# A change to a kernel

A Trainium2 kernel in raw Bass. Each change is traced through the code before it is run; then its result is given, and at the end why.

## The inputs

From the reference program:

~~~python
D_MODEL = 2048
BATCH = 1
SEQ = 256
DEPTH = 1
MEM_LEN = 256
MEM_HEADS = 4
MEM_HEAD_DIM = D_MODEL // MEM_HEADS
BLOCK_Q = 128
SB_HEADS = 8
SB_HEAD_DIM = D_MODEL // 16
SB_WIDTH = SB_HEADS * SB_HEAD_DIM
DIFF_HEADS = 8
DIFF_V_DIM = D_MODEL // 16
DIFF_QK_DIM = DIFF_V_DIM // 2
DIFF_Q_WIDTH = DIFF_HEADS * 2 * DIFF_QK_DIM
DIFF_WIDTH = DIFF_HEADS * DIFF_V_DIM
MIX_WIDTH = SB_WIDTH + DIFF_WIDTH
IN_SPLITS = (SB_WIDTH, SB_WIDTH, SB_WIDTH, DIFF_Q_WIDTH, DIFF_Q_WIDTH, DIFF_WIDTH)
IN_WIDTH = sum(IN_SPLITS)
ROPE_DIM = DIFF_QK_DIM // 4
ROPE_THETA = 500000.0
PEER_HEADS = 8
N_KEYS = 128
N_EXPERTS = N_KEYS * N_KEYS
PEER_TOPK = 16
PEER_QUERY_DIM = 256
PEER_HALF = PEER_QUERY_DIM // 2
PEER_TOKEN_BLOCK = 128
LN_EPS = 1e-5
RMS_EPS = 1e-6
DEEPNORM_ALPHA = (2 * DEPTH) ** 0.25
DEEPNORM_BETA = (8 * DEPTH) ** -0.25
kernel_name = "hybrid_stickbreak_diffattn_peer_deepnorm"
_drawn_inputs = setup_inputs
def setup_inputs(seed: int = 0) -> dict:
    key = jax.random.key(seed)
    ks = jax.random.split(key, 24)
    f32 = jnp.float32
    beta = DEEPNORM_BETA
    nrm = lambda k, shape: jax.random.normal(k, shape, dtype=f32)
    col_scale = jnp.concatenate([jnp.ones((2 * SB_WIDTH,), f32), beta * jnp.ones((SB_WIDTH,), f32),
                                 jnp.ones((2 * DIFF_Q_WIDTH,), f32), beta * jnp.ones((DIFF_WIDTH,), f32)])
    mkv_scale = jnp.concatenate([jnp.ones((D_MODEL,), f32), beta * jnp.ones((D_MODEL,), f32)])
    return {
        "x": nrm(ks[0], (BATCH, SEQ, D_MODEL)),
        "mem": nrm(ks[1], (BATCH, MEM_LEN, D_MODEL)),
        "w_in": nrm(ks[2], (DEPTH, D_MODEL, IN_WIDTH)) * (D_MODEL ** -0.5) * col_scale,
        "sb_norm_gain": 1.0 + 0.02 * nrm(ks[3], (DEPTH, SB_HEADS, SB_HEAD_DIM)),
        "df_lambda": 0.1 * nrm(ks[4], (DEPTH, 4, DIFF_QK_DIM)),
        "df_subln_gain": 1.0 + 0.02 * nrm(ks[5], (DEPTH, DIFF_V_DIM)),
        "w_o": nrm(ks[6], (DEPTH, MIX_WIDTH, D_MODEL)) * (MIX_WIDTH ** -0.5) * beta,
        "ln1_gain": 1.0 + 0.02 * nrm(ks[7], (DEPTH, D_MODEL)),
        "ln1_bias": 0.02 * nrm(ks[8], (DEPTH, D_MODEL)),
        "w_mq": nrm(ks[9], (DEPTH, D_MODEL, D_MODEL)) * (D_MODEL ** -0.5),
        "w_mkv": nrm(ks[10], (DEPTH, D_MODEL, 2 * D_MODEL)) * (D_MODEL ** -0.5) * mkv_scale,
        "w_mo": nrm(ks[11], (DEPTH, D_MODEL, D_MODEL)) * (D_MODEL ** -0.5) * beta,
        "ln2_gain": 1.0 + 0.02 * nrm(ks[12], (DEPTH, D_MODEL)),
        "ln2_bias": 0.02 * nrm(ks[13], (DEPTH, D_MODEL)),
        "w_pq": nrm(ks[14], (DEPTH, D_MODEL, PEER_HEADS * PEER_QUERY_DIM)) * (D_MODEL ** -0.5),
        "peer_sub_keys": nrm(ks[15], (DEPTH, 2, N_KEYS, PEER_HALF)) * (PEER_HALF ** -0.5),
        "peer_u": nrm(ks[16], (DEPTH, N_EXPERTS, D_MODEL)) * (D_MODEL ** -0.5),
        "peer_v": nrm(ks[17], (DEPTH, N_EXPERTS, D_MODEL)) * beta,
        "ln3_gain": 1.0 + 0.02 * nrm(ks[18], (DEPTH, D_MODEL)),
        "ln3_bias": 0.02 * nrm(ks[19], (DEPTH, D_MODEL)),
    }
def setup_inputs(seed=0):
    import zlib
    import numpy as np
    out = dict(_drawn_inputs(seed))
    spreads = {}
    factors = {'df_lambda': 3.234,
     'ln3_gain': 23.036,
     'ln3_bias': 23.541,
     'df_subln_gain': 2.676,
     'sb_norm_gain': 2.927}
    for name, (base, spread) in spreads.items():
        noise = np.random.default_rng([zlib.crc32(name.encode()), seed]).standard_normal(out[name].shape)
        drawn = base * np.exp(spread * noise) if base else spread * noise
        out[name] = __import__('jax').numpy.asarray(drawn.astype(out[name].dtype))
    for name, factor in factors.items():
        out[name] = (out[name] * factor).astype(out[name].dtype)
    return out
~~~

## The kernel

This version passes the check below. Parts that the changes do not touch are left out, as marked.

~~~python
import math
from collections import namedtuple
from contextlib import ExitStack
import concourse.bass as bass
from concourse import mybir
F32 = mybir.dt.float32
F32R = mybir.dt.float32r
U32 = mybir.dt.uint32
ALU = mybir.AluOpType
ACT = mybir.ActivationFunctionType
AX_X = mybir.AxisListType.X
P = 128
BANK = 512
# ... lines 14 to 19 left out
class Steps:
    def __init__(self, eng, sem):
        self.eng, self.sem, self.base, self.n = eng, sem, 0, 0
# ... lines 23 to 25 left out
    def wait(self, but=0):
        self.eng.wait_ge(self.sem, self.base + self.n - but)
    def enter(self, i, per):
        self.start, self.per = self.base + self.n, per
        self.base, self.n = self.start + i * per, 0
    def leave(self, times):
        assert self.n == self.per, (self.n, self.per)
        self.base, self.n = self.start + times * self.per, 0
def layer_program(nc, x, mem, w_in, sb_gain, df_lambda, df_gain, w_o, ln1_g, ln1_b, w_mq, w_mkv,
                  w_mo, ln2_g, ln2_b, w_pq, sub_keys, peer_u, peer_v, ln3_g, ln3_b, rope, out):
    D = x.shape[2]
    NT = x.shape[1] // P
    T = NT * P
    KB = D // P
    SK = 2
    NS = KB // SK
    NP = D // BANK
    SBH, DH = sb_gain.shape[1], sb_gain.shape[2]
    SBW = SBH * DH
    QD = df_lambda.shape[2]
    ROT = rope.shape[1] // 2
    PH = w_pq.shape[2] // (2 * P)
    NKEY = sub_keys.shape[2]
# ... lines 49 to 51 left out
    SB_SCALE, DF_SCALE, M_SCALE = DH ** -0.5, QD ** -0.5, (D // MH) ** -0.5
    assert (P, T, KB, NP) == (DH, 2 * P, 16, 4) and NKEY == P and PH == SBH == 8
    x_rows = x[0].rearrange("(t p) n -> p t n", p=P)
    mem_rows = mem[0].rearrange("(t p) n -> p t n", p=P)
# ... lines 56 to 62 stand in the diff
        def sb(name, cols, dt=F32):
            return ctx.enter_context(nc.sbuf_tensor(name, [P, cols], dt))
        def sem(name):
            return ctx.enter_context(nc.semaphore(name))
        RC = NT * D
        RAW, SPLIT = 8, 4
        SC = SK * BANK
        base = -(-nc.sbuf_base // 32) * 32
        TEMPS = 5632
# ... lines 72 to 76 left out
        HOME = {n: RING + s * RC for s, n in enumerate((2, 4, 6, 0, 1, 3, 5))}
        TA = RING + 7 * RC
        r0, r1, r2, r3, r4, r5, r6 = [at(f"region{n}", HOME[n], RC) for n in range(7)]
        p0, p1, p3, p4 = [at(f"parts{n}", HOME[n], RC, F32R) for n in (0, 1, 3, 4)]
        ring = at("weight_ring", 0, RING)
        ta = at("temps", TA, TEMPS)
# ... lines 83 to 87 left out
        before, neg_after, neg_ones = [masks[:, n * P:(n + 1) * P] for n in range(3)]
# ... lines 89 to 96 left out
        def mixed_rest(k):
            kind, b, hh = k // SBH, k % SBH // 2, k % 2
# ... lines 99 to 111 left out
        mem_in, mv, key_scores = rows(r6), rows(r6), rows(r6)
        def slots(r, n, first=0):
            return [r[:, (first + s) * SC:(first + s + 1) * SC] for s in range(n)]
        raw, w_hi, w_lo = slots(ring, RAW), slots(split_ring, SPLIT), slots(split_ring, SPLIT, SPLIT)
        UW = KB // 2 * P
        US = 3
# ... lines 118 to 138 stand in the diff
        u_hi = [at(f"u_hi{s}", HOME[5] + (2 * US + s) * UW, UW, F32R) for s in range(US)]
        xw = r0
# ... lines 141 to 147 stand in the diff
        e_hi, e_lo = [[ta_parts[:, 4096 + (2 * n + s) * T:4096 + (2 * n + s + 1) * T] for s in range(2)]
                      for n in range(2)]
        g_ring = [ta[:, 5120 + s * T:5120 + (s + 1) * T] for s in range(2)]
# ... lines 151 to 158 stand in the diff
            return [(slice((2 * q + n) * T, (2 * q + n + 1) * T), 2 * (q % 2) + n) for n in range(2)]
        ident = sb("ident", P)
        rope_cs = sb("rope_cs", NT * 2 * ROT)
        dfg = sb("dfg", DH)
        keysT = sb("keysT", 2 * NKEY)
        iota = sb("iota", TOPK)
        small = sb("small", 128)
        token = sb("token", NT * PH)
        idx_all = sbg[:, 0:NT * P].bitcast(U32)
# ... lines 168 to 174 stand in the diff
        k_st = ta[:, 0:512]
        df_st = ta[:, 512:1536].rearrange("p (t q c) -> p t q c", t=NT, q=2)
        ZC = 3 * P
        e_z = [ta[:, 1536 + n * ZC:1536 + (n + 1) * ZC] for n in range(2)]
        sp_z = [ta[:, 2304 + n * ZC:2304 + (n + 1) * ZC] for n in range(2)]
        sb_n = ta[:, 1536:2048].rearrange("p (b c) -> p b c", b=4)
# ... lines 181 to 191 left out
        def search_temps(r, c):
            def f(first, cols):
                return r[:, c + first:c + first + cols]
            ints = f(1216, 80).bitcast(U32)
            return Temps(sc=f(1296, 256), left=f(0, 256), cand=f(256, 256), cand_left=f(512, 256), hot=f(0, 512),
# ... lines 197 to 203 stand in the diff
        lam_s = small[:, 1:3]
        lam_e = small[:, 3:5]
# ... lines 206 to 219 left out
        pool_step, dve_step, act_step = sem("pool_step"), sem("dve_step"), sem("act_step")
# ... lines 221 to 234 left out
        z_landed, gb_landed = sem("z_landed"), sem("gb_landed")
# ... lines 236 to 241 left out
        spilled, x2_landed = sem("spilled"), sem("x2_landed")
# ... lines 243 to 245 left out
        u_landed = [sem(f"u_landed{s}") for s in range(US)]
        u_turned, u_hi_ready, u_lo_ready, u_used = sem("u_turned"), sem("u_hi_ready"), sem("u_lo_ready"), sem("u_used")
        gelu_ready = sem("gelu_ready")
        g_landed, e_scaled = [sem(f"g_landed{s}") for s in range(2)], sem("e_scaled")
# ... lines 250 to 258 stand in the diff
        PS = 2 * NS
        IN_PAIRS = w_in.shape[2] // (2 * BANK)
        MKV0 = IN_PAIRS
        WO0 = MKV0 + w_mkv.shape[2] // (2 * BANK)
# ... lines 263 to 271 left out
        def _(sp):
            def load_x(qs):
                for q in qs:
                    cols = slice(q * BANK, (q + 1) * BANK)
                    sp.dma_start(x_in[:, :, cols], x_rows[:, :, cols]).then_inc(x_landed[q], 16)
            def load_pair(w, i, pair, first=False):
                for j in range(PS):
                    if not (first and j < RAW):
                        sp.wait_ge(lo_ready, pair * PS + (j + 1 - RAW))
                    cols = w[0][:, bass.ds(i * 2 * BANK + (j // NS) * BANK, BANK)]
                    src = cols.rearrange("(s k p) n -> s p k n", s=NS, p=P)[j % NS]
                    dst = raw[j % RAW].rearrange("p (k n) -> p k n", k=SK)
                    sp.dma_start(dst, src).then_inc(w_landed[j % RAW], 16)
# ... lines 285 to 288 left out
            sp.dma_start(mem_in, mem_rows).then_inc(mem_landed, 16)
# ... lines 290 to 294 left out
            def load_query_weights(pair, js):
                rows_of = w_pq[0].rearrange("(m q k s) n -> m q s k n", m=2, q=4, k=KB // 2)
                for j in js:
                    sp.wait_ge(lo_ready, (PQ0 + pair) * PS + (j + 1 - RAW))
                    m, k = j % NS // 4, SK * (j % 4)
                    cols = slice((2 * pair + j // NS) * BANK, (2 * pair + j // NS + 1) * BANK)
                    for q in range(4):
                        dst = raw[j % RAW][32 * q:32 * q + 32, :].rearrange("p (k n) -> p k n", k=SK)
                        sp.dma_start(dst, rows_of[m][q][:, k:k + SK, cols]).then_inc(w_landed[j % RAW], 16)
            load_query_weights(0, range(12))
            sp.wait_ge(x_ready, 2 * NP)
            sp.dma_start(x2_dram, r5[:, :]).then_inc(spilled, 16)
            for c in range(8):
                dst = picked_dram.rearrange("t (c k s) -> t c k s", c=8, s=32)[:, c]
                sp.dma_start(dst, by_mixed(x2[P - PICKED:P, 1, :])[:, c // 4, :, c % 4]).then_inc(spilled, 16)
            load_query_weights(0, range(12, PS))
            load_query_weights(1, range(PS))
            def load_u(i, h, slot):
                src = peer_u[0][bass.ds(i * P, P), h * (D // 2):(h + 1) * (D // 2)]
                src = src.rearrange("(c r) (q x) -> q r c x", c=4, q=4)
                for q in range(4):
                    dst = u_raw[slot][32 * q:32 * q + 32, :].rearrange("p (c x) -> p c x", c=4)
                    sp.dma_start(dst, src[q]).then_inc(u_landed[slot], 16)
            sp.wait_ge(spilled, 16 * 9)
            sp.wait_ge(turned, 32)
            for u in range(US):
                load_u(u // 2, u % 2, u)
            for u in range(US, 8):
                sp.wait_ge(u_turned, u - US + 1)
                load_u(u // 2, u % 2, u % US)
            with sp.Fori(0, (UNITS - 8) // 6 - 0) as n:
                for k in range(6):
                    u = 8 + k
                    sp.wait_ge(u_turned, n * 6 + (u - US + 1))
                    load_u(n * 3 + u // 2, u % 2, u % US)
            for u in range(8 + (UNITS - 8) // 6 * 6, UNITS):
                sp.wait_ge(u_turned, u - US + 1)
                load_u(u // 2, u % 2, u % US)
            def load_gates(i, b):
                sp.dma_start(g_ring[b][:, 0:ET], gates_by_expert[bass.ds(i * P, P), 0:ET]).then_inc(g_landed[b], 16)
            def load_v(i, b, first=False):
# ... lines 336 to 351 stand in the diff
                    sp.wait_ge(e_scaled, i * 2 + (b - 1))
                    load_gates(i * 2 + b, b)
                    load_v(i * 2 + b, b)
            for n in range(2 * NT):
                t, cols = n // 2, slice(n % 2 * D // 2, (n % 2 + 1) * D // 2)
                sp.wait_ge(y_ready, n + 1)
                sp.dma_start(out_rows[:, t, cols], y_out[:, t, cols]).then_inc(y_stored, 16)
            sp.wait_ge(y_stored, 16 * 2 * NT)
        @block.tensor
        def _(pe):
# ... lines 362 to 369 left out
            def slices(kind, js, pair, acts, par, spare):
                b0 = 2 * par
                for j in js:
# ... lines 373 to 376 left out
                    for k in range(SK):
                        kk = j % NS * SK + k
                        a_hi, a_lo = acts[0][kk], acts[1][kk]
                        first, last = kk == 0, kk == KB - 1
# ... lines 381 to 560 left out
            def native_unit(i, h, slot, b):
                pe.wait_ge(u_turned, i * 2 + (h + 1))
                for k in range(KB // 2):
                    kk = h * (KB // 2) + k
# ... lines 565 to 572 stand in the diff
                    for n, (u, x) in enumerate(((u_hi[slot], x2T[0]), (u_hi[slot], x2T[1]), (u_lo[slot], x2T[0]))):
                        m = nc.tensor.matmul(ps[:, b, 0:ET], u[:, c], x[kk][:, 0:ET], start=kk == 0 and n == 0,
                                             stop=kk == KB - 1 and n == 2)
                m.then_inc(u_used, 1)
            def plain_block(i, b):
# ... lines 578 to 603 stand in the diff
                    m = nc.tensor.matmul(ps[:, 4 * t + q, :], e[:, c], v, start=first and n == 0, stop=False,
                                         skip_group_check=True)
                return m
            def last_block(i, b):
                pe.wait_ge(e_lo_ready, i + 1)
                for t in range(NT):
# ... lines 610 to 613 left out
                    m.then_inc(v_used, 2)
            def mix_block(i, b, first=False):
                for q in range(4):
                    if q == 0:
                        pe.wait_ge(e_lo_ready, i + 1)
                    if first and q == 0:
                        pe.wait_ge(pad_set, 1)
                    if first and q == 1:
                        pe.wait_ge(gelu_ready, NKEY + HELD)
# ... lines 623 to 625 left out
                    m.then_inc(v_used, 1)
            pe.wait_ge(gelu_ready, NKEY - 1 + HELD)
# ... lines 628 to 633 left out
            pe.wait_ge(fold_set, 5)
            pe.wait_ge(line_used, LINES)
# ... lines 636 to 640 left out
        def _(act):
# ... lines 642 to 644 left out
            act.dma_start(lam_in, df_lambda[0].rearrange("a d -> (a d)").partition_broadcast(P)).then_inc(small_landed, 16)
            act.dma_start(sbg[:, :], sb_gain[0].rearrange("h d -> (h d)").partition_broadcast(P)).then_inc(small_landed, 16)
            act.dma_start(dfg[:, :], df_gain[0].partition_broadcast(P)).then_inc(small_landed, 16)
# ... lines 648 to 702 left out
            def attention_body(b, kind):
# ... lines 704 to 728 left out
                dst, width = (r5, 2 * BANK) if kind == "cols" else (mv, BANK)
# ... lines 730 to 783 left out
            nc.scalar.activation(keysT[:, :], ps[:, 7, 0:2 * NKEY], ACT.Copy).then_inc(keysT_copied, 1)
            copy_turned_whole(p1, 24, [xw[:, g * 2 * T:(g + 1) * 2 * T] for g in range(8)])
            def copy_scores(n, tk, panels=NP):
                act.wait_ge(ks_copied, panels + CREDIT)
                nc.scalar.activation(tk.sc, r6[:, bass.ds(n * 2 * NKEY, 2 * NKEY)], ACT.Copy).then_inc(sc_ready, 1)
            def gate_exps(n, tk):
                act.wait_ge(top_ready, n + 1)
                nc.scalar.activation(tk.ntop, tk.top[:, 0:1], ACT.Copy, scale=-1.0).then_inc(ntop_ready, 1)
                act.wait_ge(ntop_ready, n + 1)
                nc.scalar.activation(tk.top, tk.top, ACT.Exp, bias=tk.ntop, accum_out=tk.gsum).then_inc(gexp_ready, 1)
            def gate_shares(n, tk):
                act.wait_ge(gexp_ready, n + 1)
                act.wait_ge(gsum_ready, n + 1)
                nc.scalar.activation(gate_all[:, bass.ds(n * TOPK, TOPK)], tk.top, ACT.Copy, scale=tk.gsum).then_inc(gate_ready, 1)
            for i in range(NP // 2):
# ... lines 799 to 808 left out
                if i == 0:
                    split_hi(PQ0, range(4, 11))
# ... lines 811 to 834 stand in the diff
                act.wait_ge(u_used, i * 2 + 2)
                nc.scalar.activation(E[:, bass.ds(i * ET, ET)], ps[:, b, 0:ET], ACT.Gelu).then_inc(gelu_ready, 1)
            def unit_hi(u, slot):
                act.wait_ge(u_turned, u + 1)
                nc.scalar.activation(u_hi[slot][:, :], u_t[slot][:, :], ACT.Copy).then_inc(u_hi_ready, 1)
            act.preload_act_table_set("gelu_and_others")
# ... lines 841 to 874 stand in the diff
                for b in range(3):
                    for h in range(2):
                        unit_hi(n * 6 + (done + 3 + 2 * b + h), (2 * b + h) % US)
                    take_hidden(n * 3 + (done // 2 + b), b)
            unit_hi(UNITS - 1, (UNITS - 1) % US)
            take_hidden(NKEY - 2, (NKEY - 2) % 3)
            def expert_parts(i, b, first=False):
                act.wait_ge(e_scaled, i + 1)
                if not first:
                    act.wait_ge(v_used, i * 4 - 4)
                nc.scalar.activation(e_hi[b][:, 0:ET], E[:, bass.ds(i * ET, ET)], ACT.Copy).then_inc(e_hi_ready, 1)
            def v_part(i, pair, b, q, first=False):
                if q % 2 == 0:
                    act.wait_ge(v_landed[2 * b + q // 2], pair * 16 + 16)
                if not first:
                    act.wait_ge(v_used, i * 4 + (q - 3))
# ... lines 891 to 898 left out
            act.wait_ge(u_turned, UNITS)
            v_part(0, 0, 0, 0, first=True)
            act.wait_ge(u_used, UNITS - 1)
            expert_parts(0, 0, True)
            v_part(0, 0, 0, 1, first=True)
            take_hidden(NKEY - 1, (NKEY - 1) % 3)
            expert_parts(1, 1, True)
            for q in range(2, 4):
                v_part(0, 0, 0, q, first=True)
            v_parts(0, 1)
# ... lines 909 to 915 stand in the diff
                    v_parts(pair, b)
            v_parts(NKEY // 2 - 1, 0)
            v_parts(NKEY // 2 - 1, 1, last=True)
        @block.gpsimd
        def _(pool):
# ... lines 921 to 948 left out
            def power(src, dst, nth):
                pool.wait_ge(ms_ready, nth)
                nc.gpsimd.tensor_tensor(dst, src, nhalf, ALU.pow).then_inc(rms_ready, 1)
# ... lines 952 to 956 left out
            def stage(b):
                nc.gpsimd.tensor_copy(k_st, r1[:, bass.ds(b * 2 * T + SBH * T, 2 * T)]).then_inc(k_staged, 1)
                src = df_qk.rearrange("p t (q c) -> p t q c", q=2)[:, :, :, bass.ds(b * 2 * P, 2 * P)]
# ... lines 960 to 974 left out
            for n, (g, b) in enumerate(((ln1_g, ln1_b), (ln2_g, ln2_b))):
                if n:
                    pool.wait_ge(x_ready, 4 * n)
                pool.dma_start(gain_b, g[0].partition_broadcast(P)).then_inc(gb_landed, 16)
                if n == 0:
                    pool.dma_start(bias_b, b[0].partition_broadcast(P)).then_inc(gb_landed, 16)
                else:
                    for c in range(8):
                        src = b[0].rearrange("(c k s) -> c k s", c=8, s=32)[c]
                        pool.dma_start(by_mixed(bias_b)[:, c // 4, :, c % 4], src.partition_broadcast(P)).then_inc(gb_landed, 16)
                pool.wait_ge(var_ready, n + 1)
                nc.gpsimd.tensor_tensor(rstd, veps, nhalf[:, 0:NT], ALU.pow).then_inc(rstd_ready, 1)
                for g in range(8):
# ... lines 988 to 990 left out
                    src = xw[:, g * 2 * T:(g + 1) * 2 * T] if n else whole[g % 4]
                    nc.gpsimd.tensor_tensor(lo, src, hi.bitcast(F32), ALU.subtract).then_inc(turned_lo_ready, 1)
# ... lines 993 to 998 left out
            pool.wait_ge(ks_ready, NP)
            pool.memset(fold, 0.0).then_inc(fold_set, 1)
# ... lines 1001 to 1007 stand in the diff
                pool.wait_ge(gate_ready, n + 1)
                if n:
                    pool.wait_ge(g_added, n * TOPK * 16)
                carry_wait()
                for j in range(n * TOPK, (n + 1) * TOPK):
# ... lines 1013 to 1046 stand in the diff
        @block.vector
        def _(dve):
            steps = Steps(dve, dve_step)
# ... lines 1050 to 1085 left out
            for t in range(NT):
                part = df_qk[:, t].rearrange("p (h c) -> p h c", c=QD)[:, :, 0:ROT]
# ... lines 1088 to 1188 left out
            def norm(z, dst, nth):
# ... lines 1190 to 1194 left out
                dve.wait_ge(gb_landed, (32, 32 + 16 + 128)[nth])
# ... lines 1196 to 1221 left out
            for h in range(MH):
# ... lines 1223 to 1225 left out
                nc.vector.tensor_scalar(nmx[:, 2 * h:2 * h + 2], mx[:, 2 * h:2 * h + 2], -M_SCALE, None,
                                        ALU.mult).then_inc(cmax_ready, 1)
# ... lines 1228 to 1240 left out
            def turn_unit(u, slot, nth, held=True):
                dve.wait_ge(u_landed[slot], nth * 64)
                if held:
# ... lines 1244 to 1251 stand in the diff
                both = [slice(s * NKEY, (s + 1) * NKEY) for s in range(2)]
                first = [slice(16 * s, 16 * s + 8) for s in range(2)]
                second = [slice(16 * s + 8, 16 * s + 16) for s in range(2)]
# ... lines 1255 to 1304 left out
                nc.vector.tensor_scalar(idx_all[:, bass.ds(n * TOPK, TOPK)], tk.idxf, float(T), token[:, bass.ds(n, 1)],
                                        ALU.mult, ALU.add).then_inc(idx_ready, 1)
            GROUPS = 13
            split_lo(PQ0, range(4, 13))
            for n in range(EARLY):
                def rest_between(k):
                    steps.wait()
# ... lines 1312 to 1318 stand in the diff
                turn_unit(u, u, 1, held=False)
            turned_at = (2, 4, 6, 9, 11, 13)
            for m in range(DENSE):
                def turn_between(k):
                    steps.wait()
                    if k in turned_at:
                        u = m * 6 + US + turned_at.index(k)
# ... lines 1326 to 1372 stand in the diff
                for q in range(4):
                    dve.wait_ge(v_hi_ready, i * 4 + (q + 1))
                    nc.vector.tensor_tensor(v_lo[q], v_raw[2 * b + q // 2][:, q % 2 * QTR:(q % 2 + 1) * QTR],
# ... lines 1376 to 1412 stand in the diff
                    dve.wait_ge(x2_landed, 256)
                chunk = [slice(q * BANK, (q + 1) * BANK) for q in range(NP)]
                for q in range(NP + 1):
                    if q < NP:
                        steps.did(nc.vector.scalar_tensor_tensor(out=y_out[:, t, chunk[q]], in0=x2_back[:, t, chunk[q]], scalar=ALPHA,
                                                                 in1=ps[:, 4 * t + q, :], op0=ALU.mult, op1=ALU.add))
# ... lines 1419 to 1423 left out
                nc.vector.tensor_scalar(veps[:, t:t + 1], mvar[:, t, 1:2], LN_EPS, None, ALU.add).then_inc(var_ready, 1)
                dve.wait_ge(gb_landed, 208)
# ... lines 1426 to 1430 left out
                for n, c in enumerate(halves_of):
                    steps.wait(but=1 - n)
                    nc.vector.scalar_tensor_tensor(out=y_out[:, t, c], in0=y_out[:, t, c], scalar=rstd[:, t:t + 1],
                                                   in1=bias3_b[:, c], op0=ALU.mult, op1=ALU.add).then_inc(y_ready, 1)
# ... lines 1435 to 1457 left out
~~~

## The check

Each version is built for the chip and then run in the instruction-level simulator with its race detector on. The run must end, and the outputs must be finite and agree with the reference within bounds. A version can fail by a data race, a semaphore race, a deadlock, NaN or inf, wrong values, a read of memory that it has not written, or a refusal by the build. The simulator fills memory that was never written with NaN and refuses most reads of bytes that still belong to an earlier tile.

## Change 1, to the kernel above

~~~diff
--- before.py
+++ after.py
@@ -56,7 +56,7 @@
     out_rows = out[0].rearrange("(t p) n -> p t n", p=P)
     gates_dram = nc.dram_tensor("gates_scratch", (P * P * T,), F32, kind="Internal").ap()
     x2_dram = nc.dram_tensor("x2_scratch", (P, NT * D), F32, kind="Internal").ap()
-    picked_dram = nc.dram_tensor("x2_picked_scratch", (32, D), F32, kind="Internal").ap()
+    picked_dram = nc.dram_tensor("x2_picked_scratch", (16, D), F32, kind="Internal").ap()
     gates_by_one = gates_dram.rearrange("(e one) -> e one", one=1)
     gates_by_expert = gates_dram.rearrange("(e t) -> e t", t=T)
     with ExitStack() as ctx:
@@ -118,21 +118,18 @@
         UNITS = 2 * NKEY
         SEARCHES = NT * PH
         EARLY, DENSE = 2, 2
-        SPREAD, MOVED = SEARCHES - EARLY - DENSE, 3
+        SPREAD = SEARCHES - EARLY - DENSE
         NATIVE = 6 * DENSE
         PER = 18
-        PLAIN = (3, 7)
-        PICKED = 32
+        PICKED = 16
+        GROUPED = P // PICKED
         ET = T - PICKED
         LINES = 2 * P * PICKED // P
-        dot_after = {6 + 2 * c: c for c in range(LINES // 2)}
-        ACTED = 72
-        add_after = {ACTED + 2 + c * 8 // 5: c for c in range(LINES // 2)}
-        def split_rank(y):
-            body, y = y // PER, y % PER
-            return body * (PER - 2 * len(PLAIN)) + y - 2 * sum(2 * b + 1 < y for b in PLAIN)
-        def is_split(y):
-            return y % PER // 2 not in PLAIN
+        LINE_FROM, SUM_FROM = 4, 54
+        ACTED = SUM_FROM - 6
+        def line_items(first, i):
+            n = (i - first) // 2 * 3 + (i - first) % 2 * 1
+            return [m for m in ((n,) if (i - first) % 2 == 0 else (n, n + 1)) if 0 <= m < LINES // 2 * 4]
         u_raw = [at(f"u_raw{s}", HOME[5] + s * UW, UW) for s in range(US)]
         u_t = [at(f"u_turned{s}", HOME[5] + (US + s) * UW, UW) for s in range(US)]
         u_lo = [at(f"u_lo{s}", HOME[5] + (US + s) * UW, UW, F32R) for s in range(US)]
@@ -141,7 +138,7 @@
         E = at("experts", 0, NKEY * ET)
         HALF, QTR = D // 2, D // 4
         r5_parts = at("parts5", HOME[5], RC, F32R)
-        v_raw = [r5[:, s * HALF:(s + 1) * HALF] for s in range(2)] + [r3[:, s * HALF:(s + 1) * HALF] for s in range(2)]
+        v_raw = [r5[:, s * HALF:(s + 1) * HALF] for s in range(2)] + [ta[:, s * HALF:(s + 1) * HALF] for s in range(2)]
         v_hi, v_lo = [[parts_at] + [r5_parts[:, 2 * HALF + n * QTR:2 * HALF + (n + 1) * QTR]] +
                       [p3[:, (4 + 2 * s + n) * QTR:(5 + 2 * s + n) * QTR] for s in range(2)]
                       for n, parts_at in enumerate((mask_parts[:, 0:QTR], sbg_parts[:, SBW - QTR:SBW]))]
@@ -151,8 +148,8 @@
         x2_back, y_out = rows(at("x2_back", 0, RC)), rows(at("y_out", RC, RC))
         ends = at("last_gain_bias", 2 * RC, 2 * D)
         gain3_b, bias3_b = ends[:, 0:D], ends[:, D:2 * D]
-        lines = [r0[:, s * D:(s + 1) * D] for s in range(2)] + [ta[:, s * D:(s + 1) * D] for s in range(2)]
-        x2_four, line_sum = r1[:, 0:D], r1[:, D:2 * D]
+        lines = [r0[:, D:2 * D], r3[:, 0:D], ta[:, D:2 * D]]
+        x2_lines, line_sum = r1[:, 0:D], r1[:, D:2 * D]
         def by_mixed(a):
             return a.rearrange("p (h k q s) -> p h k q s", h=2, q=4, s=32)
         def mixed_parts(q):
@@ -168,7 +165,8 @@
         gate_all = sbg[:, NT * P:2 * NT * P]
         fold, pick_of = keysT[:, 0:P], keysT[:, P:2 * P].bitcast(U32)
         line_of, line_gate = rope_cs[:, 0:PICKED].bitcast(U32), rope_cs[:, PICKED:2 * PICKED]
-        line_dot, line_act = dfg[:, 0:PICKED], dfg[:, PICKED:2 * PICKED]
+        line_quarter = dfg[:, 0:4 * PICKED]
+        line_dot, line_act = dfg[:, 4 * PICKED:5 * PICKED], dfg[:, 5 * PICKED:6 * PICKED]
         cos2 = rope_cs[:, :].rearrange("p (t c) -> p t c", t=NT)[:, :, 0:ROT]
         sin2 = rope_cs[:, :].rearrange("p (t c) -> p t c", t=NT)[:, :, ROT:2 * ROT]
         HR = ROT // 2
@@ -197,7 +195,7 @@
                          hot_v=f(512, 512), val=f(1024, 32), ixf=f(1056, 32), ijf=f(1088, 32), picked=f(1120, 32),
                          top=f(1152, 16), idxf=f(1168, 16), gsum=f(1184, 1), ntop=f(1185, 1), ix=ints[:, 0:32],
                          pos=ints[:, 32:48], ij=ints[:, 48:80])
-        tk_first, tk_last = search_temps(r4, 0), search_temps(r6, 4 * T)
+        tk = search_temps(ta, 2048)
         lam_in = ta[:, 0:4 * QD]
         lam_pr = ta[:, 4 * QD:5 * QD]
         neg_lam = small[:, 0:1]
@@ -250,9 +248,9 @@
         v_landed = [sem(f"v_landed{s}") for s in range(4)]
         e_hi_ready, e_lo_ready, v_hi_ready, v_lo_ready = sem("e_hi_ready"), sem("e_lo_ready"), sem("v_hi_ready"), sem("v_lo_ready")
         v_used = sem("v_used")
-        pick_ready, pick_landed, x2_four_landed = sem("pick_ready"), sem("pick_landed"), sem("x2_four_landed")
+        pick_ready, pick_landed, x2_lines_landed = sem("pick_ready"), sem("pick_landed"), sem("x2_lines_landed")
         fold_set, pad_set = sem("fold_set"), sem("pad_set")
-        line_landed = [sem(f"line_landed{s}") for s in range(4)]
+        line_landed = [sem(f"line_landed{s}") for s in range(3)]
         line_used, line_acted, line_weighed = sem("line_used"), sem("line_acted"), sem("line_weighed")
         waited, waited_dve = sem("waited"), sem("waited_dve")
         y_ready, y_stored = sem("y_ready"), sem("y_stored")
@@ -336,16 +334,14 @@
                 for n in range(2):
                     if first and b == 0:
                         sp.wait_ge(u_turned, UNITS - n)
-                    elif first:
-                        sp.wait_ge(u_used, UNITS)
-                    else:
+                    elif not first:
                         sp.wait_ge(v_lo_ready, i * 4 + (2 * n + 2 - 8))
                     sp.dma_start(v_raw[2 * b + n], peer_v[0][bass.ds(i * NKEY, NKEY), n * HALF:(n + 1) * HALF])\
                         .then_inc(v_landed[2 * b + n], 16)
             sp.wait_ge(g_added, NT * PH * TOPK * 16)
             for b in range(2):
                 load_gates(b, b)
-            for b in range(2):
+            for b in (1, 0):
                 load_v(b, b, first=True)
             with sp.Fori(1, NKEY // 2) as i:
                 for b in range(2):
@@ -565,8 +561,8 @@
                     m = nc.tensor.matmul(ps[:, b, 0:ET], u_t[slot][:, k * P:(k + 1) * P], xw[:, kk * T:kk * T + ET],
                                          start=kk == 0, stop=kk == KB - 1)
                 m.then_inc(u_used, 1)
-            def split_unit(rank, h, slot, b):
-                pe.wait_ge(u_lo_ready, rank + (h + 1))
+            def split_unit(i, h, slot, b):
+                pe.wait_ge(u_lo_ready, i * 2 + (h + 1 - NATIVE))
                 for k in range(KB // 2):
                     kk = h * (KB // 2) + k
                     c = slice(k * P, (k + 1) * P)
@@ -578,26 +574,22 @@
                 pe.wait_ge(gelu_ready, i + 1)
                 for h in range(2):
                     native_unit(i, h, (2 * b + h) % US, b)
-            def split_block(i, b, rank):
+            def split_block(i, b):
                 pe.wait_ge(gelu_ready, i + 1)
                 for h in range(2):
-                    split_unit(rank, h, (2 * b + h) % US, b)
+                    split_unit(i, h, (2 * b + h) % US, b)
             with pe.Fori(0, DENSE) as m:
                 for b in range(3):
                     plain_block(m * 3 + b, b)
             with pe.Fori(0, SPREAD) as m:
                 for b in range(PER // 2):
-                    i = m * (PER // 2) + (NATIVE // 2 + b)
-                    if b in PLAIN:
-                        plain_block(i, b % 3)
-                    else:
-                        split_block(i, b % 3, m * split_rank(PER) + split_rank(2 * b))
+                    split_block(m * (PER // 2) + (NATIVE // 2 + b), b % 3)
             done = NATIVE // 2 + SPREAD * PER // 2
             with pe.Fori(0, (NKEY - done) // 3) as m:
                 for b in range(3):
-                    split_block(m * 3 + (done + b), b, m * 6 + (split_rank(SPREAD * PER) + 2 * b))
+                    split_block(m * 3 + (done + b), b)
             for i in range(NKEY - (NKEY - done) % 3, NKEY):
-                split_block(i, i % 3, split_rank(SPREAD * PER) + 2 * (i - done))
+                split_block(i, i % 3)
             def products(t, q, b, first=False):
                 c = slice(t * P, (t + 1) * P)
                 for n, (e, v) in enumerate(((e_hi[b], v_hi[q]), (e_hi[b], v_lo[q]), (e_lo[b], v_hi[q]))):
@@ -811,24 +803,24 @@
                     take_queries(0)
                     split_hi(PQ0, [11])
                     take_scores(0)
-                    copy_scores(0, tk_first, 1)
+                    copy_scores(0, tk, 1)
                     split_hi(PQ0, range(12, 19))
                     take_queries(1)
                     split_hi(PQ0, [19])
                     take_scores(1)
-                    gate_exps(0, tk_first)
-                    copy_scores(1, tk_first, 1)
+                    gate_exps(0, tk)
+                    copy_scores(1, tk, 1)
                     split_hi(PQ0, range(20, 23))
-                    gate_shares(0, tk_first)
+                    gate_shares(0, tk)
                     split_hi(PQ0, [23])
                 else:
                     split_hi(PQ0 + i, range(8, 11))
                     take_queries(0)
                     split_hi(PQ0 + i, [11])
                     take_scores(0)
-                    gate_exps(1, tk_first)
+                    gate_exps(1, tk)
                     split_hi(PQ0 + i, range(12, 16))
-                    gate_shares(1, tk_first)
+                    gate_shares(1, tk)
                     take_queries(1)
                     take_scores(1)
             def take_hidden(i, b):
@@ -841,34 +833,27 @@
             for m in range(DENSE):
                 n = m + EARLY
                 last = m == DENSE - 1
-                copy_scores(n, tk_first)
+                copy_scores(n, tk)
                 for b in range(3):
                     take_hidden(m * 3 + b, b)
                     if b == 1:
-                        gate_exps(n, tk_first)
+                        gate_exps(n, tk)
                         if last:
                             for u in range(NATIVE, NATIVE + 2):
                                 unit_hi(u, u % US)
                 if last:
                     unit_hi(NATIVE + 2, (NATIVE + 2) % US)
-                gate_shares(n, tk_first)
-            def spread_search(m, tk):
-                n = m + (EARLY + DENSE)
-                copy_scores(n, tk)
+                gate_shares(n, tk)
+            act.preload_act_table_set("gelu_and_others")
+            with act.Fori(0, SPREAD) as m:
+                copy_scores(m + (EARLY + DENSE), tk)
                 for b in range(PER // 2):
                     for h in range(2):
-                        y = 3 + 2 * b + h
-                        if is_split(y):
-                            unit_hi(m * PER + (NATIVE + y), (2 * b + h) % US)
+                        unit_hi(m * PER + (NATIVE + 3 + 2 * b + h), (2 * b + h) % US)
                     take_hidden(m * (PER // 2) + (NATIVE // 2 + b), b % 3)
                     if b == 5:
-                        gate_exps(n, tk)
-                gate_shares(n, tk)
-            act.preload_act_table_set("gelu_and_others")
-            with act.Fori(0, SPREAD - MOVED) as m:
-                spread_search(m, tk_first)
-            with act.Fori(SPREAD - MOVED, SPREAD) as m:
-                spread_search(m, tk_last)
+                        gate_exps(m + (EARLY + DENSE), tk)
+                gate_shares(m + (EARLY + DENSE), tk)
             act.preload_act_table_set("gelu_and_others")
             done = NATIVE + SPREAD * PER
             with act.Fori(0, (UNITS - 4 - done) // 6) as n:
@@ -909,7 +894,7 @@
             with act.Fori(1, ACTED // 2) as pair:
                 for b in range(2):
                     v_parts(pair, b)
-            act.wait_ge(line_used, LINES // 2)
+            act.wait_ge(line_used, LINES // 2 + 1)
             nc.scalar.activation(line_act, line_dot, ACT.Gelu).then_inc(line_acted, 1)
             with act.Fori(ACTED // 2, NKEY // 2 - 1) as pair:
                 for b in range(2):
@@ -1001,7 +986,8 @@
             pool.wait_ge(fold_set, 1)
             for j in range(4):
                 d = slice(32 * j, 32 * j + 32)
-                nc.gpsimd.tensor_copy(fold[d, P - 32:P], ident[d, d]).then_inc(fold_set, 1)
+                nc.gpsimd.tensor_tensor(fold[d, P - 16:P], ident[d, 32 * j:32 * j + 16], ident[d, 32 * j + 16:32 * j + 32],
+                                        ALU.add).then_inc(fold_set, 1)
             pool.wait_ge(fold_set, 5)
             for n in range(NT * PH):
                 pool.wait_ge(idx_ready, n + 1)
@@ -1013,34 +999,34 @@
                     pool.indirect_dma_start(gates_by_one, bass.IndirectOffsetOnAxis(ap=idx_all[:, j:j + 1], axis=0),
                                             gate_all[:, j:j + 1], None, compute_op=ALU.add).then_inc(g_added, 16)
             pool.wait_ge(pick_ready, 1)
-            for j in range(4):
-                to, of = slice(32 * j, 32 * j + 32), slice(P - PICKED, P)
-                pool.dma_start(line_of[to], pick_of[of, 32 * j:32 * j + 32]).then_inc(pick_landed, 16)
-                pool.dma_start(line_gate[to], gate_all[of, P + 32 * j:P + 32 * j + 32]).then_inc(pick_landed, 16)
+            for j in range(GROUPED):
+                to, of = slice(PICKED * j, PICKED * j + PICKED), slice(P - PICKED, P)
+                pool.dma_start(line_of[to], pick_of[of, 16 * j:16 * j + 16]).then_inc(pick_landed, 16)
+                pool.dma_start(line_gate[to], gate_all[of, P + 16 * j:P + 16 * j + 16]).then_inc(pick_landed, 16)
             pool.wait_ge(u_used, UNITS - 1)
             for e in e_hi + e_lo:
                 m = pool.memset(e[:, ET:T].bitcast(F32), 0.0)
             m.then_inc(pad_set, 1)
-            pool.wait_ge(u_used, UNITS)
-            for j in range(4):
-                pool.dma_start(x2_four[32 * j:32 * j + 32, :], picked_dram).then_inc(x2_four_landed, 16)
-            pool.wait_ge(pick_landed, 128)
+            pool.wait_ge(v_used, 4)
+            for j in range(GROUPED):
+                pool.dma_start(x2_lines[PICKED * j:PICKED * j + PICKED, :], picked_dram).then_inc(x2_lines_landed, 16)
+            pool.wait_ge(pick_landed, 2 * GROUPED * 16)
             for c in range(LINES):
-                if c >= 4:
-                    pool.wait_ge(line_used, c - 3)
+                if c >= 3:
+                    pool.wait_ge(line_used, c - 2 + int(c - 3 >= LINES // 2))
                 carry_wait()
                 k = c % PICKED
-                pool.indirect_dma_start(lines[c % 4], None, (peer_u if c < PICKED else peer_v)[0],
-                                        bass.IndirectOffsetOnAxis(ap=line_of[:, k:k + 1], axis=0)).then_inc(line_landed[c % 4], 16)
-                if c == LINES // 2 + 12:
-                    pool.wait_ge(e_lo_ready, 64)
-                    pool.dma_start(gain3_b, ln3_g[0].partition_broadcast(P)).then_inc(gb_landed, 16)
-                    pool.dma_start(bias3_b, ln3_b[0].partition_broadcast(P)).then_inc(gb_landed, 16)
-                if LINES // 2 + 12 <= c < LINES // 2 + 28:
-                    t, q = divmod(c - LINES // 2 - 12, 8)
-                    src = by_mixed(x2_dram[:, t * D:(t + 1) * D])[:, q // 4, :, q % 4]
-                    dst = x2_back[:, t, q * T:(q + 1) * T].rearrange("p (k s) -> p k s", s=32)
-                    pool.dma_start(dst, src).then_inc(x2_landed, 16)
+                pool.indirect_dma_start(lines[c % 3], None, (peer_u if c < PICKED else peer_v)[0],
+                                        bass.IndirectOffsetOnAxis(ap=line_of[:, k:k + 1], axis=0)).then_inc(line_landed[c % 3], 16)
+            pool.wait_ge(e_lo_ready, NKEY - 32)
+            pool.dma_start(gain3_b, ln3_g[0].partition_broadcast(P)).then_inc(gb_landed, 16)
+            pool.dma_start(bias3_b, ln3_b[0].partition_broadcast(P)).then_inc(gb_landed, 16)
+            for n in range(16):
+                t, q = divmod(n, 8)
+                pool.wait_ge(e_lo_ready, NKEY - 31 + n)
+                src = by_mixed(x2_dram[:, t * D:(t + 1) * D])[:, q // 4, :, q % 4]
+                dst = x2_back[:, t, q * T:(q + 1) * T].rearrange("p (k s) -> p k s", s=32)
+                pool.dma_start(dst, src).then_inc(x2_landed, 16)
             for t in range(NT):
                 pool.wait_ge(var_ready, 3 + t)
                 nc.gpsimd.tensor_tensor(rstd[:, t:t + 1], veps[:, t:t + 1], nhalf[:, 0:1], ALU.pow).then_inc(rstd_ready, 1)
@@ -1244,8 +1230,8 @@
                     dve.wait_ge(u_used, u - (US - 1))
                 nc.vector.transpose(u_t[slot][:, :].rearrange("p (k c r) -> p c k r", k=KB // 2, c=4),
                                     u_raw[slot][:, :].rearrange("p (c k s) -> p c k s", c=4, k=KB // 2)).then_inc(u_turned, 1)
-            def unit_lo(rank, slot):
-                dve.wait_ge(u_hi_ready, rank + 1)
+            def unit_lo(u, slot):
+                dve.wait_ge(u_hi_ready, u - (NATIVE - 1))
                 nc.vector.tensor_tensor(u_lo[slot][:, :], u_t[slot][:, :], u_hi[slot][:, :].bitcast(F32),
                                         ALU.subtract).then_inc(u_lo_ready, 1)
             def search(n, tk, gap):
@@ -1312,7 +1298,7 @@
                     if k % 2 == 1:
                         split_lo(PQ0, [13 + 8 * n + k // 2])
                 dve.wait_ge(sc_ready, n + 1)
-                search(n, tk_first, rest_between)
+                search(n, tk, rest_between)
                 split_lo(PQ0, [20 + 8 * n])
             split_lo(PQ0, range(13 + 8 * EARLY, 2 * PS))
             for u in range(US):
@@ -1326,47 +1312,41 @@
                         turn_unit(u, u % US, u // US + 1)
                     elif m == DENSE - 1 and k in (12, 14):
                         u = NATIVE + (k - 12) // 2
-                        unit_lo(u - NATIVE, u % US)
+                        unit_lo(u, u % US)
                 dve.wait_ge(sc_ready, m + (EARLY + 1))
-                search(m + EARLY, tk_first, turn_between)
+                search(m + EARLY, tk, turn_between)
             def turn_and_lo(k, m, order=lambda: None):
                 u = NATIVE + US + k
-                split = is_split(k + 2)
-                if not split:
-                    order()
                 turn_unit(m * PER + u, u % US, m * (PER // US) + (u // US + 1))
-                if split:
-                    order()
-                    unit_lo(m * split_rank(PER) + split_rank(k + 2), (u - 1) % US)
+                order()
+                unit_lo(m * PER + (u - 1), (u - 1) % US)
             def spread_search(m, tk):
                 for k in range(PER - 15):
                     turn_and_lo(k, m)
                 turn_and_lo(PER - 15, m, lambda: dve.wait_ge(sc_ready, m + (EARLY + DENSE + 1)))
                 search(m + (EARLY + DENSE), tk, lambda k: turn_and_lo(PER - 15 + k, m, steps.wait))
-            for first, end, tk in ((0, SPREAD - MOVED, tk_first), (SPREAD - MOVED, SPREAD, tk_last)):
-                with dve.Fori(first, end) as m:
-                    steps.enter(m - first if first else m, GROUPS)
-                    spread_search(m, tk)
-                steps.leave(end - first)
+            with dve.Fori(0, SPREAD) as m:
+                steps.enter(m, GROUPS)
+                spread_search(m, tk)
+            steps.leave(SPREAD)
             dve.wait_ge(idx_ready, SEARCHES)
-            nc.vector.tensor_scalar(pick_of[P - PICKED:P, :], idx_all[P - PICKED:P, P:2 * P], 8, None,
+            nc.vector.tensor_scalar(pick_of[P - 32:P, :], idx_all[P - 32:P, P:2 * P], 8, None,
                                     ALU.logical_shift_right).then_inc(pick_ready, 1)
             done = NATIVE + SPREAD * PER
-            ranked = split_rank(SPREAD * PER)
             with dve.Fori(0, (UNITS - 4 - done) // 6) as n:
                 for k in range(6):
                     u = done + US + k
                     turn_unit(n * 6 + u, u % US, n * 2 + (u // US + 1))
-                    unit_lo(n * 6 + (ranked + US + k - 1), (u - 1) % US)
+                    unit_lo(n * 6 + (u - 1), (u - 1) % US)
             u = UNITS - 1
             turn_unit(u, u % US, u // US + 1)
-            unit_lo(ranked + u - 1 - done, (u - 1) % US)
-            unit_lo(ranked + u - done, u % US)
+            unit_lo(u - 1, (u - 1) % US)
+            unit_lo(u, u % US)
             def scale(i, b):
                 dve.wait_ge(g_landed[b], i // 2 * 16 + 16 if isinstance(i, int) else i * 8 + (16 - 8 * b))
                 now = E[:, bass.ds(i * ET, ET)]
                 nc.vector.tensor_tensor(now, now, g_ring[b][:, 0:ET], ALU.mult).then_inc(e_scaled, 1)
-            def rests(i, b, last=False):
+            def rests(i, b, between=lambda q: None, last=False):
                 dve.wait_ge(e_hi_ready, i + 1)
                 nc.vector.tensor_tensor(e_lo[b][:, 0:ET], E[:, bass.ds(i * ET, ET)], e_hi[b][:, 0:ET].bitcast(F32), ALU.subtract)\
                     .then_inc(e_lo_ready, 1)
@@ -1376,37 +1356,54 @@
                                             v_hi[q].bitcast(F32), ALU.subtract).then_inc(v_lo_ready, 1)
                     if q == 0 and not last:
                         scale(i + 1, 1 - b)
+                    between(q)
             dve.wait_ge(gelu_ready, 1 + HELD)
             scale(0, 0)
             dve.wait_ge(gelu_ready, NKEY - 1 + HELD)
-            def line_here(c):
-                dve.wait_ge(line_landed[c % 4], c // 4 * 16 + 16)
-            def dot_line(c):
+            def dot_quarter(n):
+                c, q = divmod(n, 4)
+                if n == 0:
+                    dve.wait_ge(x2_lines_landed, GROUPED * 16)
+                if q == 0:
+                    dve.wait_ge(line_landed[c % 3], c // 3 * 16 + 16)
+                part = slice(q * BANK, (q + 1) * BANK)
+                m = nc.vector.tensor_tensor_reduce(lines[c % 3][:, part], lines[c % 3][:, part], x2_lines[:, part],
+                                                   1.0, 0.0, ALU.mult, ALU.add, line_quarter[:, n:n + 1])
+                if q == 3:
+                    m.then_inc(line_used, 1)
+            def add_quarter(n):
+                c, q = divmod(n, 4)
+                slot = (LINES // 2 + c) % 3
+                if q == 0:
+                    dve.wait_ge(line_landed[slot], (LINES // 2 + c) // 3 * 16 + 16)
+                    if c == 0:
+                        dve.wait_ge(line_weighed, 1)
+                    else:
+                        dve.wait_ge(line_used, LINES // 2 + 1 + c)
+                part = slice(q * BANK, (q + 1) * BANK)
                 if c == 0:
-                    dve.wait_ge(x2_four_landed, 64)
-                line_here(c)
-                nc.vector.tensor_tensor_reduce(lines[c % 4], lines[c % 4], x2_four, 1.0, 0.0, ALU.mult, ALU.add,
-                                               line_dot[:, c:c + 1]).then_inc(line_used, 1)
-            def add_line(c):
-                line_here(LINES // 2 + c)
-                if c == 0:
-                    dve.wait_ge(line_weighed, 1)
-                    m = nc.vector.tensor_scalar(line_sum, lines[c % 4], line_dot[:, c:c + 1], None, ALU.mult)
+                    m = nc.vector.tensor_scalar(line_sum[:, part], lines[slot][:, part], line_dot[:, 0:1], None, ALU.mult)
                 else:
-                    dve.wait_ge(line_used, LINES // 2 + c)
-                    m = nc.vector.scalar_tensor_tensor(out=line_sum, in0=lines[c % 4], scalar=line_dot[:, c:c + 1],
-                                                       in1=line_sum, op0=ALU.mult, op1=ALU.add)
-                m.then_inc(line_used, 1)
+                    m = nc.vector.scalar_tensor_tensor(out=line_sum[:, part], in0=lines[slot][:, part],
+                                                       scalar=line_dot[:, c:c + 1], in1=line_sum[:, part],
+                                                       op0=ALU.mult, op1=ALU.add)
+                if q == 3:
+                    m.then_inc(line_used, 1)
             for i in range(NKEY):
-                rests(i, i % 2, last=i == NKEY - 1)
-                if i in dot_after:
-                    dot_line(dot_after[i])
-                if i == ACTED + 1:
+                def line_work(q):
+                    for first, work in ((LINE_FROM, dot_quarter), (SUM_FROM, add_quarter)):
+                        for k, n in enumerate(line_items(first, i) if i >= first else ()):
+                            if q == 1 + 2 * k:
+                                work(n)
+                rests(i, i % 2, line_work, last=i == NKEY - 1)
+                if i == ACTED - 2:
+                    dve.wait_ge(line_used, LINES // 2)
+                    nc.vector.tensor_reduce(line_dot, line_quarter.rearrange("p (c q) -> p c q", q=4), AX_X,
+                                            ALU.add).then_inc(line_used, 1)
+                if i == ACTED + 2:
                     dve.wait_ge(line_acted, 1)
-                    dve.wait_ge(pick_landed, 128)
+                    dve.wait_ge(pick_landed, 2 * GROUPED * 16)
                     nc.vector.tensor_tensor(line_dot, line_act, line_gate, ALU.mult).then_inc(line_weighed, 1)
-                if i in add_after:
-                    add_line(add_after[i])
             for t in range(NT):
                 dve.wait_ge(v_used, NKEY * 4 - 2 + 2 * t)
                 if t == 0:
~~~

### Trace

1. The diff in order.
 - `picked_dram` goes from 32 rows to 16.
 - `SPREAD` loses `MOVED`; `PLAIN`, `split_rank` and `is_split` go. `PICKED` = 16, `GROUPED` = 8, `ET` = 240, `LINES` = 32, `ACTED` = 48. `line_items` replaces the two dictionaries.
 - `v_raw[2:4]` move from r3 to `ta[:, 0:2048]`.
 - `lines` becomes three slots: r0 upper half, r3 lower half, `ta[:, 2048:4096]`. `x2_four` becomes `x2_lines`.
 - `line_quarter`, `line_dot` and `line_act` go into `dfg`.
 - `tk_first`/`tk_last` (r4, r6) become one `tk = search_temps(ta, 2048)`.
 - Semaphores: `x2_lines_landed`, and three `line_landed`.
 - SP `load_v`: the first load for b = 1 loses its wait on `u_used`, and the order becomes (1, 0).
 - PE: every block after `DENSE` is split, with new `u_lo_ready` counts.
 - ACT: one spread loop with `unit_hi` for every unit in it, and a `line_used` wait on `LINES // 2 + 1` in place of `LINES // 2`.
 - Pool: fold by addition, picks in 8 groups, line loop over 3 slots, late loads gated by `e_lo_ready`.
 - DVE: unit counts, `pick_of` on 32 partitions, quartered line work, one new reduce.

2. Column map. `RC` = 2*2048 = 4096. `HOME` order (2, 4, 6, 0, 1, 3, 5) gives `HOME[5]` = RING + 24576 and `TA` = RING + 28672 = `HOME[5]` + 4096. The definition of RING is left out, but the distance between r5 and `ta` does not need it.

3. `E` grows to 128*240 = 30720 columns from 0. It was 28672, which equals `HOME[0]` if RING is 16384 (8 raw and 8 split slots of 1024). On that reading it now covers r0's first 2048 columns. Is `xw` still read when those are written? Column 28672 falls at i = 119. `native_unit` reads `xw` only in `plain_block`, now i = 0..5, so they are dead. The upper half of r0, for `lines[0]`, starts exactly at 30720. Clear.

4. Scores in r6 (24576 up) against `E`: i = 102 is the first to reach them. The last `copy_scores` (n = 15) is at the head of the body with i = 105..113. The body before it writes i = 102..104, up to r6 column 624, which holds scores n = 0..2, already copied. DVE searches them only after `sc_ready`, and ACT waits for `top_ready` of each search in `gate_exps`, so ACT knows these copies complete before it overwrites them. Clear.

5. Where do the unit buffers lie? `UW` = 8*128 = 1024 and `US` = 3. `u_t[s]` is at `HOME[5] + (US + s) * UW`: offsets 3072, 4096, 5120. From 4096 on this is `ta`, so `u_t[1]` = `ta[0:1024]` and `u_t[2]` = `ta[1024:2048]`, with `u_lo` in the same bytes. `u_hi[s]` is at `HOME[5] + (2 * US + s) * UW`: 6144, 7168, 8192, which is `ta[2048:3072]`, `ta[3072:4096]`, `ta[4096:5120]`. The unchanged code agrees: `e_hi` starts at `ta` column 4096 and waits for `u_used` 255, the last use of slot 2 (unit 254).

6. Does the new `tk` meet these? `search_temps(ta, 2048)` puts `left` at 2048, `cand` at 2304, `hot` at 2048..2560, `hot_v` at 2560..3072, `val` at 3072, `top` at 3200, `gsum` at 3232 and `sc` at 3344..3600. The first 1024 columns are exactly `u_hi[0]`; the rest lies in `u_hi[1]`. The searches and the split units run interleaved by design, so both are live at once.

7. By hand at the last DENSE trip (m = 1, n = 3). ACT runs `gate_exps(3, tk)`, which puts the exponentials in `tk.top` (`ta` 3200..3216). It then runs `unit_hi(12, 0)`, writing `ta[2048:3072]`, and `unit_hi(13, 1)`, writing `ta[3072:4096]`. Then comes `gate_shares`, which reads `tk.top` and `tk.gsum`, now weights of unit 13.
 On DVE, `search(3, tk, turn_between)` is still running. It does `turn_unit` at k = 11 and 13 and `unit_lo` at k = 12 and 14. ACT's `unit_hi(13)` waits only for `u_turned` 14, and DVE waits for `u_hi_ready` 2 only at k = 14. DVE search work around k = 13 on `tk` has no wait against that ACT write.

8. Spread trip m = 0: `copy_scores(4, tk)` writes `ta[3344:3600]`, inside `u_hi[1]`. It waits for `ks_copied`, a count from the query phase. PE's `split_unit` for unit 13 reads `u_hi[1]`, and that `copy_scores` has no wait on `u_used` for it. During the same search ACT's `unit_hi` fills slots 0, 1, 2 again and again, each waiting only for `u_turned`. ACT and DVE, and ACT and PE, touch the same SBUF bytes unordered. Most search lines are left out, but `tk.sc`, `tk.top` and `u_hi` are all printed.

9. The moved `v_raw`. For b = 1 and `first`, `elif not first` leaves no wait. SP has waited only for `g_added` 4096, which follows `idx_ready` 16, raised at the end of the sixteenth search. After the spread loop DVE still turns units from 12 + 216 + 3 = 231 on into `u_t` slots 0..2, and PE reads `u_lo` there to unit 255. The load of expert rows 128..255 into `ta[0:2048]` is issued first, before the `u_turned` 256 wait of b = 0. Nothing orders this DMA with `turn_unit`, `unit_lo` or PE: a second race.

10. Line counts. Items 0..63 run from i = 4 to i = 46 (item 63 at the even step 46), before the reduce at `ACTED - 2` = 46. `line_used` goes 16, then 17, and ACT's wait for 17 stands before pair 24. Pool at c = 19 waits for 17 + 1 = 18, reached by the first `add_quarter` line. For c = 16 the wait is 14. No cycle.

11. Widths and operands. `line_act` ends at 96 of `dfg`'s 128 columns. The fold addition on Pool has both SBUF inputs in one quadrant and no PSUM. `pick_of[96:128]` starts on a quadrant. `x2_lines` in r1 is loaded after `v_used` 4, behind all units on PE. `unit_lo(12)` waits for `u_hi_ready` 1, and PE for i = 6, h = 0 waits for `u_lo_ready` 1. All agree.

12. Weighing. Semaphore counts and sizes hold. The `tk` over `u_hi` overlap is met first, at the end of the dense phase, with no ordering between ACT's `unit_hi` and DVE's search. The unguarded `load_v` is a second race later. The overlap also spoils the gates, but an output comparison comes after the run, and the race detector acts within it. The forecast is a failure by a data race in `ta`.

Verdict before the run: it fails with a data race (chance of passing: 3 in 100).

### Result

The version failed with a data race.

~~~text
RaceCondition: Single-core race (core 0)
WRITE(temps_61) without proper synchronization with prior op WRITE(u_hi0_77) which is Activation instruction #543, but this WRITE is only synchronized with Activation instructions through #538.
Prior Instruction I-8334 : ACT Activation wait:S[u_turned]>=13 out=[dt.float32r@u_hi0_77_set:[[1024, 128], [1, 1024]]] in=[dt.float32@u_turned0_71_set:[[1024, 128], [1, 1024]], 0, 1, 0] func=ActivationFunctionType.Copy  update:S[u_hi_ready]++1
Current Instruction I-11245 : DVE TensorTensor wait:S[dve_step]>=167 out=[dt.float32@temps_61_set+2048:[[5632, 128], [1, 512]]] in=[dt.float32@temps_61_set+3136:[[5632, 128], [1, 32], [0, 16]], dt.float32@iota_set:[[16, 128], [0, 32], [1, 16]]] op=AluOpType.is_equal  update:S[dve_step]++1
~~~

## Trying a fix

Steps 6 and 7 already found it: `temps_61` from column 2048 is `tk.hot`, and `u_hi0_77` is `u_hi[0]` in the same bytes. DVE #11245 overwrites what ACT #543 wrote under `u_turned` >= 13; DVE is ordered only behind ACT #538. Separate bytes are needed, and step 9's load needs a guard.

~~~diff
--- before.py
+++ after.py
@@ -196,5 +196,5 @@
                          top=f(1152, 16), idxf=f(1168, 16), gsum=f(1184, 1), ntop=f(1185, 1), ix=ints[:, 0:32],
                          pos=ints[:, 32:48], ij=ints[:, 48:80])
-        tk = search_temps(ta, 2048)
+        tk, tk_spread = search_temps(r4, 0), search_temps(r0, D)
         lam_in = ta[:, 0:4 * QD]
         lam_pr = ta[:, 4 * QD:5 * QD]
@@ -335,5 +335,7 @@
                     if first and b == 0:
                         sp.wait_ge(u_turned, UNITS - n)
-                    elif not first:
+                    elif first:
+                        sp.wait_ge(u_used, UNITS - 1)
+                    else:
                         sp.wait_ge(v_lo_ready, i * 4 + (2 * n + 2 - 8))
                     sp.dma_start(v_raw[2 * b + n], peer_v[0][bass.ds(i * NKEY, NKEY), n * HALF:(n + 1) * HALF])\
@@ -342,5 +344,5 @@
             for b in range(2):
                 load_gates(b, b)
-            for b in (1, 0):
+            for b in range(2):
                 load_v(b, b, first=True)
             with sp.Fori(1, NKEY // 2) as i:
@@ -847,5 +849,5 @@
             act.preload_act_table_set("gelu_and_others")
             with act.Fori(0, SPREAD) as m:
-                copy_scores(m + (EARLY + DENSE), tk)
+                copy_scores(m + (EARLY + DENSE), tk_spread)
                 for b in range(PER // 2):
                     for h in range(2):
@@ -853,6 +855,6 @@
                     take_hidden(m * (PER // 2) + (NATIVE // 2 + b), b % 3)
                     if b == 5:
-                        gate_exps(m + (EARLY + DENSE), tk)
-                gate_shares(m + (EARLY + DENSE), tk)
+                        gate_exps(m + (EARLY + DENSE), tk_spread)
+                gate_shares(m + (EARLY + DENSE), tk_spread)
             act.preload_act_table_set("gelu_and_others")
             done = NATIVE + SPREAD * PER
@@ -1328,5 +1330,5 @@
             with dve.Fori(0, SPREAD) as m:
                 steps.enter(m, GROUPS)
-                spread_search(m, tk)
+                spread_search(m, tk_spread)
             steps.leave(SPREAD)
             dve.wait_ge(idx_ready, SEARCHES)
~~~

The first four searches return to r4, ahead of `E`. The spread ones use r0's upper half, past `E`'s end at 30720, after `u_used` has shown ACT and DVE that `xw` is dead. `u_used` 255 covers the last use of slots 1 and 2 before `load_v` fills them. The printed orders look closed. The risk left is hidden: splitting every unit may make DVE wait for a `unit_hi` that stands behind `gate_exps`, since `top_ready`'s place is left out. Chance of passing: 68 in 100.

The patched version passed the check.

The patched version passed, so the simulator ran the restored r4 searches, the spread searches in r0's upper half and the guarded `load_v` together; none was tested alone, nor was any run on a chip. The patch cures the fault and keeps the single spread loop. It gives up `ta` for the temporaries and the early, reversed load for b = 1. The r0 bound rests on a RING of 16384, whose definition is left out.

## Why change 1 failed

The rule that the message and the code give: when two engines access the same bytes and at least one of them writes, a wait must order the two, directly or through other waits. Here a wait alone would not do if it came while both contents are still needed: `u_hi[0]` must hold unit 12 until PE has read it, so the buffers need separate bytes. Before the change `tk_first` stood in r4, apart from `u_hi`. A chip can be harmed: the Trainium skill's overview page calls unsynchronized access to the same memory a real hazard, and a one-hot pattern written over `u_hi[0]` before `unit_lo` or PE has read it gives them wrong weights.

The trace in hindsight. The forecast was right. Steps 5 and 6 decided it by laying `u_hi` and `tk` on the same `ta` columns. Step 7 placed the conflict in the last dense trip and listed `unit_hi(12, 0)`, but spelled out the missing wait for unit 13, while the message reports unit 12.

One premise of step 9 is false: before the first `load_v` SP has waited not only for `g_added` but also, in its last `load_u`, for `u_turned` 253. The unguarded load can therefore still meet only the last few units in slots 1 and 2, such as 253 and 254, and not all units from 231 on; by the code its race stands. Steps 6 and 7 rested partly on left-out search lines, and steps 3 and 4 on an assumed RING of 16384.

The failing run settles the `tk` doubt only, and did not reach the first `load_v` for b = 1 into `ta[0:2048]`. The patched version closes that race as well, by a wait for `u_used` 255, but no run showed the race by itself.

To carry over. When temporaries move into a shared region, lay every buffer alive at the same time on its absolute columns, including buffers placed past the end of their named neighbour, as `u_hi` is placed from `HOME[5]` but lies in `ta`.
